# A change to a kernel

A Trainium2 kernel in raw Bass. Each change is traced through the code before it is run; then its result is given, and at the end why.

## The inputs

From the reference program:

~~~python
D_MODEL = 1024
BATCH = 1
SEQ = 512
DEPTH = 2
GRID_W = 64
D_MIX = D_MODEL
ATTN_WIDTH = D_MIX // 2
SSD_WIDTH = D_MIX - ATTN_WIDTH
HEAD_DIM = 64
N_Q_HEADS = ATTN_WIDTH // HEAD_DIM
N_KV_HEADS = 2
KV_WIDTH = N_KV_HEADS * HEAD_DIM
Q_BLOCK = 128
ROPE_THETA = 10000.0
ROPE_AXIS_DIM = HEAD_DIM // 2
SSD_HEAD_DIM = 64
SSD_HEADS = SSD_WIDTH // SSD_HEAD_DIM
SSD_GROUPS = 2
D_STATE = 128
D_CONV = 5
CONV_PAD = D_CONV // 2
CHUNK = 128
CONV_CH = SSD_WIDTH + 2 * SSD_GROUPS * D_STATE
DT_MIN = 0.001
DT_MAX = 0.1
D_IN_PROJ = ATTN_WIDTH + 2 * KV_WIDTH + SSD_WIDTH + CONV_CH + 2 * SSD_HEADS
D_FF = -(-8 * D_MODEL // (3 * 256)) * 256
EPS = 1e-6
SWA_Q_HEADS = 8
SWA_KV_HEADS = 2
WINDOW = 128
BLOCK = 128
DIFF_HEADS = 4
DIFF_QK_DIM = 64
DIFF_V_DIM = 2 * DIFF_QK_DIM
D_FF_2 = ((8 * D_MODEL // 3 + 127) // 128) * 128
CONV_WIDTH = 3
NEG = -1e30
SWA_Q = SWA_Q_HEADS * HEAD_DIM
SWA_KV = SWA_KV_HEADS * HEAD_DIM
DIFF_Q = DIFF_HEADS * 2 * DIFF_QK_DIM
def setup_inputs(seed=0):
    out = dict(first_inputs(seed))
    for name, value in second_inputs(seed + 1).items():
        if name != "x":
            out[name + "_2"] = value
    return out
def setup_inputs(seed=0):
    import zlib
    import numpy as np
    out = dict(_drawn_inputs(seed))
    spreads = {}
    factors = {'q_norm_w': 8.0,
     'k_norm_w': 8.0,
     'norm_ffn_w': 2.749,
     'g_attn_2': 2.987,
     'qn_a_2': 8.0,
     'kn_a_2': 8.0,
     'sink_2': 8.0,
     'qn_b_2': 7.747,
     'kn_b_2': 8.0,
     'lk2_2': 4.905,
     'subln_2': 3.865,
     'g_ffn_2': 3.123,
     'conv_b_2': 4.474}
    for name, (base, spread) in spreads.items():
        noise = np.random.default_rng([zlib.crc32(name.encode()), seed]).standard_normal(out[name].shape)
        drawn = base * np.exp(spread * noise) if base else spread * noise
        out[name] = __import__('jax').numpy.asarray(drawn.astype(out[name].dtype))
    for name, factor in factors.items():
        out[name] = (out[name] * factor).astype(out[name].dtype)
    return out
~~~

## The kernel

This version passes the check below. Parts that the changes do not touch are left out, as marked.

~~~python
from contextlib import ExitStack
import numpy as np
import concourse.bass as bass
from concourse import mybir
F32 = mybir.dt.float32
F32R = mybir.dt.float32r
BF16 = mybir.dt.bfloat16
ALU = mybir.AluOpType
ACT = mybir.ActivationFunctionType
AX = mybir.AxisListType
P = 128
D_MODEL, SEQ, LAYERS = 1024, 512, 2
KT = D_MODEL // P
TB = SEQ // P
HD = 64
# ... lines 16 to 18 left out
COLS = 256
GW = KT * COLS
# ... lines 21 to 24 left out
FIRST = [0]
for _in in (IN_A, IN_A, IN_B, IN_B):
# ... lines 27 to 32 stand in the diff
A_MIX, A_FFN = 0, 8
A_CW, A_CB = 16, 56
A_SSDN = 64
A_QN, A_KN = 68, 132
A_DTB, A_ALOG, A_DSKIP = 196, 212, 228
A_FIN = 236
# ... lines 39 to 46 left out
C_ID, C_LE, C_GT, C_LT, C_GE, C_NLT, C_NGT = (i * P for i in range(7))
# ... lines 48 to 50 left out
NC = C_UNIT + 8
def build(nc, weights, params_a, params_b, consts, x_in, x_out):
    with ExitStack() as ctx:
        def sb(name, shape, dt=F32):
            return ctx.enter_context(nc.sbuf_tensor(name, shape, dt))
        def sem(name):
            return ctx.enter_context(nc.semaphore(name))
# ... lines 58 to 68 left out
        ones = sb("ones", [P, P])
# ... lines 70 to 84 left out
        tiny = sb("tiny", [P, 32])
        lam = sb("lam", [P, 8])
        cst = sb("cst", [P, NC])
        row_w = sb("row_w", [P, 2, P], F32R)
        row_v = sb("row_v", [P, 2, P], F32R)
# ... lines 90 to 93 left out
        mix = overlay(ctx, "space_mix", [("h_mix_hi", [P, KT, SEQ], F32R), ("h_mix_lo", [P, KT, SEQ], F32R)],
                      [(f"a_spare{n}", [P, SEQ], F32) for n in range(2 * KT)],
                      [(f"a_rank{n}", [P, SEQ], F32R) for n in range(2 * KT)])
        h_mix_hi, h_mix_lo = mix["h_mix_hi"], mix["h_mix_lo"]
        w_raw = [sb(f"w_raw{s}", [P, GW]) for s in range(2)]
        w_hi = [sb(f"w_hi{s}", [P, GW], F32R) for s in range(2)]
        w_lo = [sb(f"w_lo{s}", [P, GW], F32R) for s in range(2)]
        ident = cst[:, C_ID:C_ID + P]
        with ExitStack() as stage:
# ... lines 103 to 110 left out
            A |= overlay(
                stage, "space_a_temp",
                [("a_table", [P, 4, TB, HD], F32), ("a_pad0", [P, SEQ + 4], F32), ("a_pad1", [P, SEQ + 4], F32),
                 ("a_conv0", [P, SEQ], F32), ("a_conv1", [P, SEQ], F32), ("a_sqs", [P, 640], F32),
# ... lines 115 to 126 stand in the diff
                        [("b_qa", [P, TB, 512], F32), ("b_ka", [P, TB, 128], F32), ("b_squares2", [P, TB, 512], F32),
# ... lines 128 to 132 left out
            for n, shape, dt in (("b_va", [P, TB, 128], F32), ("b_vb", [P, TB, 512], F32),
                                 ("b_kd_hi", [P, 2, SEQ], F32R), ("b_kd_lo", [P, 2, SEQ], F32R)):
                B[n] = stage.enter_context(nc.sbuf_tensor(n, shape, dt))
# ... lines 136 to 149 left out
        banks = ctx.enter_context(nc.psum_tensor("bank", [P, 8, 512], F32))
        bank = [banks[:, j, :] for j in range(8)]
# ... lines 152 to 160 left out
        w_in = [sem(f"w_in{s}") for s in range(2)]
        w_hi_done = sem("w_hi_done")
        w_ready = sem("w_ready")
        bank_done = sem("bank_done")
# ... lines 165 to 199 left out
        dt_v, dt_s = sem("dt_v"), sem("dt_s")
        ac_ready, pfx_done, pfx_ready = sem("ac_ready"), sem("pfx_done"), sem("pfx_ready")
        st_in, st_done, st_ready = sem("st_in"), sem("st_done"), sem("st_ready")
# ... lines 203 to 210 stand in the diff
        def first_cols(k):
            return slice((k % 4) * GW // 4, (k % 4 + 1) * GW // 4)
        def done_with(g, half):
            return 2 * g + half + 1
# ... lines 215 to 239 left out
        def _(sp):
# ... lines 241 to 247 left out
            for g in range(2, TOTAL):
                sp.wait_ge(w_ready, g - 1)
                cols = slice(0, width_of(g))
                sp.dma_start(w_raw[g % 2][:, cols], weights[g][:, cols]).then_inc(w_in[g % 2], 16)
# ... lines 252 to 256 left out
        def _(act):
            def split_hi(g):
                s = g % 2
                act.wait_ge(w_in[s], 16 * (g // 2))
                act.wait_ge(bank_done, 2 * (g - 2) + 2)
                cols = slice(0, width_of(g))
                nc.scalar.activation(w_hi[s][:, cols], w_raw[s][:, cols], ACT.Copy).then_inc(w_hi_done, 1)
            def split_half(g, part):
                s = g % 2
                act.wait_ge(w_in[s], 16 * (g // 2))
                act.wait_ge(bank_done, 2 * (g - 2) + 2)
# ... lines 268 to 273 stand in the diff
                    act.wait_ge(x_arrived[tile - 24], 16)
                else:
                    act.wait_ge(x_ready, x_at(lay, tile))
            def norm_hi(hi, k, weight):
                nc.scalar.activation(hi[:, k, :], residual[:, k, :], ACT.Identity, scale=weight).then_inc(h_hi_done, 1)
# ... lines 279 to 283 left out
            def final_square(k):
# ... lines 285 to 287 left out
                nc.scalar.activation(out[:, :], residual[:, k, :], ACT.Square,
                                     scale=par_a[:, 0, A_FIN + k:A_FIN + k + 1]).then_inc(sq2_done, 1)
# ... lines 290 to 399 left out
            for lay in range(LAYERS):
# ... lines 401 to 426 left out
                def conv_middle(m):
# ... lines 428 to 433 left out
                    nc.scalar.activation(acc[:, :], pad[:, 2:SEQ + 2], ACT.Identity,
                                         bias=par[:, A_CB + m:A_CB + m + 1],
                                         scale=par[:, A_CW + 16 + m:A_CW + 17 + m]).then_inc(conv_mid, 1)
                def conv_act(m):
                    acc = A[f"a_conv{m % 2}"]
                    act.wait_ge(conv_out, 8 * lay + m + 1)
                    dst = acc[:, :] if m < 4 else A["a_bct"][:, m - 4, :]
                    nc.scalar.activation(dst, acc[:, :], ACT.Silu).then_inc(conv_silu, 1)
                def take_tile(m):
# ... lines 443 to 456 stand in the diff
                conv_middle(2)
# ... lines 458 to 475 left out
                for m in range(4):
# ... lines 477 to 503 stand in the diff
                def group_squares(c):
# ... lines 505 to 520 left out
                for i in range(20):
# ... lines 522 to 531 stand in the diff
                        pair_copy(lay, i - 2, 512, pts)
# ... lines 533 to 639 left out
        def _(dve):
            def split_lo(g):
                s = g % 2
                cols = slice(0, width_of(g))
                dve.wait_ge(w_hi_done, g + 1)
                nc.vector.tensor_tensor(w_lo[s][:, cols], w_raw[s][:, cols], w_hi[s][:, cols].bitcast(F32),
                                        ALU.subtract).then_inc(w_ready, 1)
# ... lines 647 to 833 left out
            for lay in range(LAYERS):
# ... lines 835 to 854 left out
                def conv_start(m):
# ... lines 856 to 858 left out
                    dve.wait_ge(bank_done, done_with(g, half))
# ... lines 860 to 862 left out
                def conv_taps(m):
                    pad, acc = A[f"a_pad{m % 2}"], A[f"a_conv{m % 2}"]
                    dve.wait_ge(conv_mid, 8 * lay + m + 1)
                    for tap in (0, 1, 3, 4):
                        last = nc.vector.scalar_tensor_tensor(acc[:, :], pad[:, tap:tap + SEQ],
                                                              par[:, A_CW + 8 * tap + m:A_CW + 8 * tap + m + 1], acc[:, :],
                                                              ALU.mult, ALU.add)
# ... lines 870 to 872 left out
# ... lines 873 to 878 stand in the diff
                                        par[:, A_DTB:A_DTB + 16].unsqueeze(1).to_broadcast([P, TB, 16]), ALU.add)
                dve.drain()
                nc.vector.scalar_tensor_tensor(dt[1], dt[0], -1.0, dt[0], ALU.mult, ALU.max).then_inc(dt_v, 1)
                split_lo(g0 + 5)
                rope_a(1)
# ... lines 884 to 895 stand in the diff
                conv_start(4)
                conv_taps(3)
                split_lo(g0 + 8)
# ... lines 899 to 903 left out
                split_lo(g0 + 9)
                rope_a(3)
                conv_taps(6)
# ... lines 907 to 950 stand in the diff
                        dve.wait_ge(st_done, 6 * lay + d + 1)
                    nc.vector.tensor_tensor(by_head((A_SF, A_SB)[d][j % 2]), by_head(A["a_x"][:, c, :]),
                                            over_dims(A["a_coef"][:, 32 * d + 8 * c:32 * d + 8 * c + 8]), ALU.mult).then_inc(st_in, 1)
                def state_step(j, d):
                    c = j if d == 0 else 3 - j
                    if j == 1 and d == 0:
                        dve.wait_ge(st_ready, 6 * lay + 2)
                    new, old = (A["a_state"][:, 3 * d + j - n, :] for n in range(2))
                    tot = pfx[:, 128 + 16 * c + 8 * d:128 + 16 * c + 8 * d + 8]
                    nc.vector.tensor_tensor(by_head(new), by_head(old), over_dims(tot), ALU.mult)
                    dve.drain()
# ... lines 962 to 981 stand in the diff
                    if c == 3:
                        dve.wait_ge(yn_done, 4 * lay + 1)
                    if c >= 1:
                        last = nc.vector.tensor_tensor(by_head(y), by_head(bank[2][:, :]), over_dims(pfx[:, 8 * c:8 * c + 8]), ALU.mult)
                    if c < 3:
                        last = nc.vector.tensor_tensor(by_head(sq[1][:, :] if c >= 1 else y), by_head(bank[3][:, :]),
                                                       over_dims(pfx[:, 96 + 8 * c:96 + 8 * c + 8]), ALU.mult)
                    last.then_inc(yi_free, 1)
                    dve.drain()
                    if 1 <= c < 3:
                        nc.vector.tensor_tensor(y, y, sq[1][:, :], ALU.add)
# ... lines 993 to 999 stand in the diff
                    y = A[f"a_y{c % 3}"][:, :]
                    if c == 2:
                        dve.wait_ge(z_done, lay + 1)
                    nc.vector.tensor_tensor(y, y, A["a_silu_z"][:, c, :], ALU.mult).then_inc(gn_in, 1)
                def y_var(c):
                    dve.wait_ge(gn_sq, 4 * lay + c + 1)
                    cols = tiny[:, 16 + 2 * c:18 + 2 * c]
                    nc.vector.tensor_scalar(cols, cols, 1.0 / 256, EPS, ALU.mult, ALU.add).then_inc(gn_var, 1)
                def take_gate():
                    dve.wait_ge(bank_done, done_with(g0 + 9, 1))
                    for t in (2, 3):
# ... lines 1011 to 1018 stand in the diff
                    turned_lo(m)
                for i in range(1, 19):
                    if i >= 5 and i % 4 == 1:
                        t = (i - 5) // 4
                        dve.wait_ge(e_done, 32 * lay + 8 * t + 8)
# ... lines 1024 to 1035 stand in the diff
                        normalise(lay, (i - 6) // 4, A["a_r"], A["a_on"])
                    if i >= 8 and i % 4 == 0:
                        out_lo(lay, (i - 8) // 4, A["a_on"], A["a_ot_hi"], A["a_ot_lo"])
                    if i in (16, 17):
# ... lines 1040 to 1075 stand in the diff
                gate_y(3)
# ... lines 1077 to 1251 left out
        def _(pool):
            nc.gpsimd.memset(neg_half[:, :], -0.5)
            pool.drain()
            def norm(n):
                for k in range(1, KT):
                    pool.wait_ge(sq_done, 8 * n + k + 1)
                    nc.gpsimd.tensor_tensor(sq_sum[:, :], sq_sum[:, :], sq[k % 2][:, :], ALU.add).then_inc(sum_done, 1)
                    if n == 2 * LAYERS:
                        pool.wait_ge(sq2_done, k + 1)
                        nc.gpsimd.tensor_tensor(silu[0][:, :], silu[0][:, :], up[k % 2][:, :], ALU.add).then_inc(sum2_done, 1)
# ... lines 1262 to 1266 left out
            def group_factors(lay, c):
                pool.wait_ge(gn_var, 4 * lay + c + 1)
                nc.gpsimd.tensor_tensor(tiny[:, 24 + 2 * (c % 2):26 + 2 * (c % 2)], tiny[:, 16 + 2 * c:18 + 2 * c],
# ... lines 1270 to 1288 stand in the diff
                                            cst[:, C_HEAD:C_HEAD + 4].unsqueeze(2).to_broadcast([P, 4, P]), ALU.mult).then_inc(rank_ready, 1)
                def by_unit(q, n):
                    nc.gpsimd.tensor_tensor(A_UNITS[q][n][:, :].rearrange("p (u s) -> p u s", s=P),
# ... lines 1292 to 1297 stand in the diff
                by_unit(0, 1)
                by_head_rows(1)
# ... lines 1300 to 1306 stand in the diff
                lay = l + LAYERS
                norm(2 * lay)
                for n, col in enumerate((0, None, 10, 18)):
# ... lines 1310 to 1319 left out
                def split_lo(g):
                    s = g % 2
                    pool.wait_ge(w_ready, g)
                    pool.wait_ge(w_hi_done, g + 1)
                    for n in range(4):
                        cols = slice(n * GW // 4, (n + 1) * GW // 4)
                        nc.gpsimd.tensor_tensor(w_lo[s][:, cols], w_raw[s][:, cols], w_hi[s][:, cols].bitcast(F32), ALU.subtract)
                    pool.drain().then_inc(w_ready, 1)
# ... lines 1328 to 1348 left out
        def _(pe):
# ... lines 1350 to 1356 left out
            def open_bank(j, g):
                if uses(j, g) > 0:
                    pe.wait_ge(bank_free[j], uses(j, g))
# ... lines 1360 to 1579 left out
            for lay in range(LAYERS):
# ... lines 1581 to 1591 left out
                for second in range(2):
                    enter(g0 + 2 + second)
                    for half in range(2):
# ... lines 1595 to 1600 stand in the diff
                        pe.wait_ge(xt_free, 6 * lay + m - 1)
# ... lines 1602 to 1617 left out
                for g in range(4):
# ... lines 1619 to 1629 stand in the diff
                        pair_half(g0 + 8, second, half, ahead=first_scores if second == 1 else None)
                        if second == 0:
                            turn_channels(4 + half)
# ... lines 1633 to 1638 stand in the diff
                                turn_query(m)
                turn_query(2)
                turn_query(3)
                def second_scores():
                    open_bank(0, g0 + 10)
                    open_bank(1, g0 + 10)
# ... lines 1645 to 1668 stand in the diff
                        pe.wait_ge(dec_ready, 16 * lay + u - 2)
                    q, n = u // 8, (u // 4) % 2
                    pe.wait_ge(rank_ready, 6 * lay + (2, 3, 5, 6)[u // 4])
                    mm(bank[j][:, :], id_bf[:, :], mask_bf[:, 2 * (u % 2), :].unsqueeze(1).to_broadcast([P, 4, P]), start=True, stop=False)
                    mm(bank[j][:, :], A_UNITS[q][n][:, (u % 4) * P:(u % 4 + 1) * P], A_ROWS[q][:, :], start=False, stop=True).then_inc(d_done, 1)
                def scores(c):
                    if c >= 1:
                        pe.wait_ge(sm_ready, 4 * lay + c)
                    ls = slice(c * P, (c + 1) * P)
                    for g in range(2):
                        at = 256 * (c % 2) + g * P
                        last = mm(bank[1][:, at:at + P], A["a_bct"][:, g, ls], A["a_bct"][:, 2 + g, ls], start=True, stop=True)
                    last.then_inc(sc_done, 1)
# ... lines 1682 to 1690 left out
                def carried(c):
                    if c == 0:
                        pe.wait_ge(st_ready, 6 * lay + 6)
                    else:
                        pe.wait_ge(yi_free, 4 * lay + c)
                    ls = slice(c * P, (c + 1) * P)
                    for dd, on in ((0, c >= 1), (1, c < 3)):
                        for g2 in range(2):
                            if on:
                                at = 3 * dd + (c - 1 if dd == 0 else 2 - c)
                                last = mm(bank[2 + dd][:, 256 * g2:256 * g2 + 256], A["a_bct"][:, 2 + g2, ls],
# ... lines 1702 to 1720 stand in the diff
                def last():
                    exponents(1)
                    scores(0)
# ... lines 1724 to 1754 stand in the diff
            for l in range(LAYERS):
                lay = l + LAYERS
                g0 = FIRST[lay]
# ... lines 1758 to 1880 left out
E_BANKS = (5, 6, 7)
ST_BANKS = (3, 2)
Y_BANKS = (0, 4)
# ... lines 1884 to 1892 left out
    cols = [p.astype(np.float32) for p in parts]
# ... lines 1894 to 1916 left out
    for kind, w, cols, rows in parts:
# ... lines 1918 to 1985 left out
~~~

## The check

Each version is built for the chip and then run in the instruction-level simulator with its race detector on. The run must end, and the outputs must be finite and agree with the reference within bounds. A version can fail by a data race, a semaphore race, a deadlock, NaN or inf, wrong values, a read of memory that it has not written, or a refusal by the build. The simulator fills memory that was never written with NaN and refuses most reads of bytes that still belong to an earlier tile.

## Change 1, to the kernel above

~~~diff
--- before.py
+++ after.py
@@ -27,6 +27,7 @@
     FIRST.append(FIRST[-1] + _in + QUARTERS + FFN_GROUPS)
 TOTAL = FIRST[-1]
 EPS = 1e-6
+SMALLEST = 1e-37
 NEG = -1e30
 HEADS, SSD_STATE = 8, 128
 RS = HEADS * HD
@@ -115,12 +116,13 @@
                  ("a_m1", [P, 640], F32)],
                 [(f"a_{n}", [P, 512], F32) for n in ("p00", "p01", "p10", "p11", "pt00", "pt01", "pt10", "pt11", "r", "on")],
                 [(f"a_{n}", [P, 512], F32) for n in
-                 ("e0", "e1", "e2", "mx0", "mx1", "sm0", "sm1", "y0", "y1", "y2")])
+                 ("e00", "e01", "e10", "e11", "sm", "mx0", "mx1", "y0", "y1", "y2")],
+                [("a_ahead", [P, 9 * 512], F32), ("a_logs", [P, 256], F32), ("a_lead", [P, 256], F32R)])
             spare = [mix[f"a_spare{n}"][:, :] for n in range(2 * KT)]
-            A_SUMS = spare[14]
-            A_LEAD, A_ROWS, A_UNITS = (mix["a_rank15"], [mix[f"a_rank{n}"] for n in (6, 7)],
+            A_SUMS, A_LOGS, A_LEAD = A["a_state"][:, 5, :], A["a_logs"], A["a_lead"]
+            A_ROWS, A_UNITS = ([mix[f"a_rank{n}"] for n in (6, 7)],
                                        [[mix[f"a_rank{n}"] for n in pair] for pair in ((14, 15), (3, 11))])
-            A_XF, A_XB, A_XD = ([spare[n] for n in pair] for pair in ((0, 8), (1, 9), (2, 10)))
+            A_XD = [spare[n] for n in (2, 10)]
             A_SF, A_SB = ([spare[n] for n in pair] for pair in ((4, 12), (5, 13)))
         with ExitStack() as stage:
             B = overlay(stage, "space_b_early",
@@ -203,8 +205,11 @@
         xc_ready, sm_ready = sem("xc_ready"), sem("sm_ready")
         sums_in, lead_ready, rows_ready, rank_ready = (sem(n) for n in ("sums_in", "lead_ready", "rows_ready", "rank_ready"))
         yi_free, yn_done = sem("yi_free"), sem("yn_done")
-        d_done, sc_done, dec_ready, m_ready, ym_done, yi_done, y_taken = (
-            sem(n) for n in ("d_done", "sc_done", "dec_ready", "m_ready", "ym_done", "yi_done", "y_taken"))
+        d_done, sc_done, dec_ready, ym_done, yi_done, y_taken = (
+            sem(n) for n in ("d_done", "sc_done", "dec_ready", "ym_done", "yi_done", "y_taken"))
+        m_ready, both_ready = sem("m_ready"), sem("both_ready")
+        logs_in = sem("logs_in")
+        w_hi_part = sem("w_hi_part")
         z_raw, z_done = sem("z_raw"), sem("z_done")
         gn_in, gn_sq, gn_var, gn_rs = (sem(n) for n in ("gn_in", "gn_sq", "gn_var", "gn_rs"))
         out_done = sem("out_done")
@@ -268,6 +273,14 @@
                 cols = slice(part * GW // 2, (part + 1) * GW // 2)
                 nc.scalar.activation(w_hi[s][:, cols], w_raw[s][:, cols], ACT.Copy)
                 if part == 1:
+                    act.drain().then_inc(w_hi_done, 1)
+            def split_quarter(lay, g, part):
+                s = g % 2
+                act.wait_ge(w_in[s], 16 * (g // 2))
+                act.wait_ge(bank_done, 2 * (g - 2) + 2)
+                cols = slice(part * GW // 4, (part + 1) * GW // 4)
+                nc.scalar.activation(w_hi[s][:, cols], w_raw[s][:, cols], ACT.Copy).then_inc(w_hi_part, 1)
+                if part == 3:
                     act.drain().then_inc(w_hi_done, 1)
             def wait_tile(lay, tile):
                 if lay < 0:
@@ -443,14 +456,35 @@
                     act.wait_ge(xt_done, 6 * lay + m + 1)
                     dst = A["a_x"][:, :, m * P:(m + 1) * P] if m < 4 else A["a_b"][:, :, (m - 4) * P:(m - 3) * P]
                     nc.scalar.activation(dst, bank[5 + m % 2][:, :].rearrange("p (t c) -> p t c", t=TB), ACT.Copy).then_inc(xt_free, 1)
-                act.wait_ge(dt_v, 2 * lay + 1)
+                act.wait_ge(dt_v, 3 * lay + 1)
                 nc.scalar.activation(A["a_dt"][:, 1, :], A["a_dt"][:, 1, :], ACT.Exp, scale=-1.0)
                 nc.scalar.activation(tiny[:, 0:16], par[:, A_ALOG:A_ALOG + 16], ACT.Exp).then_inc(dt_s, 1)
-                act.wait_ge(dt_v, 2 * lay + 2)
+                act.wait_ge(dt_v, 3 * lay + 2)
                 nc.scalar.activation(A["a_dt"][:, 3, :], A["a_dt"][:, 2, :], ACT.Ln).then_inc(dt_s, 1)
+                def step_logs():
+                    act.wait_ge(dt_v, 3 * lay + 3)
+                    act.wait_ge(sums_in, 2 * lay + 1)
+                    nc.scalar.activation(A["a_dt"][:, 4, :], A["a_dt"][:, 5, :], ACT.Ln)
+                    act.drain()
+                    nc.scalar.activation(A_LOGS[:, :].rearrange("p (q k n) -> p q k n", q=2, k=4)[:, :, 0:2, :],
+                                         A["a_dt"][:, 4, :].rearrange("p (q n) -> p q n", q=2).unsqueeze(2).to_broadcast([P, 2, 2, 32]),
+                                         ACT.Copy, scale=-1.0)
+                    act.drain().then_inc(logs_in, 1)
+                def prefix_decays():
+                    act.wait_ge(pfx_done, lay + 1)
+                    nc.scalar.activation(A["a_pfx"][:, :], bank[4][:, 0:192], ACT.Exp).then_inc(pfx_ready, 1)
+                    sums = bank[4][:, 192:448].rearrange("p (q l) -> p q l", l=P)
+                    lead = A_LEAD[:, :].rearrange("p (q l) -> p q l", l=P)
+                    nc.scalar.activation(lead[32:64], sums[32:64], ACT.Copy)
+                    nc.scalar.activation(lead[96:128], sums[96:128], ACT.Copy)
+                    nc.scalar.activation(row_v[64:96, :, :], sums[64:96], ACT.Copy)
+                    nc.scalar.activation(row_w[0:32, :, :], sums[0:32], ACT.Copy, scale=-1.0)
+                    act.drain().then_inc(lead_ready, 1)
                 conv_middle(0)
                 split_hi(g0 + 6)
+                step_logs()
                 conv_middle(1)
+                prefix_decays()
                 conv_act(0)
                 split_hi(g0 + 7)
                 conv_act(1)
@@ -477,27 +511,18 @@
                     turned_hi(m)
                 evict_z(0)
                 conv_act(7)
-                def prefix_decays():
-                    act.wait_ge(pfx_done, lay + 1)
-                    nc.scalar.activation(A["a_pfx"][:, :], bank[3][:, 0:192], ACT.Exp).then_inc(pfx_ready, 1)
-                    sums = bank[3][:, 192:448].rearrange("p (q l) -> p q l", l=P)
-                    lead = A_LEAD[:, 0:256].rearrange("p (q l) -> p q l", l=P)
-                    nc.scalar.activation(lead[32:64], sums[32:64], ACT.Copy)
-                    nc.scalar.activation(lead[96:128], sums[96:128], ACT.Copy)
-                    nc.scalar.activation(row_v[64:96, :, :], sums[64:96], ACT.Copy)
-                    nc.scalar.activation(row_w[0:32, :, :], sums[0:32], ACT.Copy, scale=-1.0)
-                    act.drain().then_inc(lead_ready, 1)
                 def decay(u):
+                    w, d = divmod(u, 2)
                     act.wait_ge(d_done, 16 * lay + u + 1)
-                    if u >= 3:
-                        act.wait_ge(m_ready, 16 * lay + u - 2)
-                    nc.scalar.activation(A[f"a_e{u % 3}"][:, :], bank[E_BANKS[u % 3]][:, :], ACT.Exp).then_inc(dec_ready, 1)
+                    if w >= 2:
+                        act.wait_ge(m_ready, 8 * lay + w - 1)
+                    nc.scalar.activation(A[f"a_e{w % 2}{d}"][:, :], bank[E_BANKS[u % 3]][:, :], ACT.Exp).then_inc(dec_ready, 1)
                 def take_scores(c):
                     act.wait_ge(sc_done, 4 * lay + c + 1)
                     if c >= 2:
-                        act.wait_ge(m_ready, 16 * lay + 4 * (c - 1))
+                        act.wait_ge(m_ready, 8 * lay + 2 * (c - 1))
                     at = 256 * (c % 2)
-                    nc.scalar.activation(A[f"a_sm{c % 2}"][:, 0:256], bank[1][:, at:at + 256], ACT.Copy).then_inc(sm_ready, 1)
+                    nc.scalar.activation(A["a_sm"][:, at:at + 256], bank[1][:, at:at + 256], ACT.Copy).then_inc(sm_ready, 1)
                 def first_state(d):
                     act.wait_ge(st_done, 6 * lay + d + 1)
                     nc.scalar.activation(A["a_state"][:, 3 * d, :], bank[ST_BANKS[d]][:, :], ACT.Copy).then_inc(st_ready, 1)
@@ -522,10 +547,8 @@
                     if i == 1:
                         for m in (4, 5):
                             turned_hi(m)
-                    if i == 4:
-                        prefix_decays()
-                    if i in (6, 8):
-                        split_hi(g0 + 7 + i // 2)
+                    if 4 <= i < 12:
+                        split_quarter(lay, g0 + 9 + i // 4, i % 4)
                     if i < 16:
                         pair_exp(lay, i, 0, 512, probs)
                     if 2 <= i < 18:
@@ -873,6 +896,45 @@
                 dt = [A["a_dt"][:, j, :] for j in range(7)]
                 def turned_lo(m):
                     tile_lo(m, 10 * lay, h_mix_hi[:, m, :], h_mix_lo[:, m, :])
+                def finish_dt():
+                    nc.vector.tensor_scalar(dt[4], dt[2], -1.0, None, ALU.add)
+                    dve.drain()
+                    nc.vector.tensor_scalar(dt[5], dt[4], 0.0, None, ALU.is_equal)
+                    dve.drain()
+                    nc.vector.tensor_tensor(dt[4], dt[4], dt[5], ALU.add)
+                    dve.drain()
+                    nc.vector.reciprocal(dt[6], dt[4])
+                    dve.wait_ge(dt_s, 2 * lay + 2)
+                    nc.vector.tensor_tensor(dt[3], dt[3], dt[5], ALU.add)
+                    dve.drain()
+                    nc.vector.tensor_tensor(dt[3], dt[3], dt[6], ALU.mult)
+                    dve.drain()
+                    nc.vector.tensor_tensor(dt[3], dt[3], dt[1], ALU.mult)
+                    dve.drain()
+                    nc.vector.scalar_tensor_tensor(dt[2], dt[0], 0.0, dt[3], ALU.max, ALU.add)
+                    dve.drain()
+                    nc.vector.tensor_scalar(dt[5], dt[2], SMALLEST, None, ALU.max).then_inc(dt_v, 1)
+                    nc.vector.scalar_tensor_tensor(dt[0].rearrange("p (c j) -> p c j", c=TB), dt[2].rearrange("p (c j) -> p c j", c=TB), -1.0,
+                                                   tiny[:, 0:16].unsqueeze(1).to_broadcast([P, TB, 16]), ALU.mult, ALU.mult).then_inc(ac_ready, 1)
+                pfx = A["a_pfx"]
+                dtv = dt[2].rearrange("p (c j) -> p c j", c=TB)
+                def by_head(tile):
+                    return tile.rearrange("p (h d) -> p h d", d=HD)
+                def over_dims(cols):
+                    return cols.unsqueeze(2).to_broadcast([P, 8, HD])
+                def state_coefs():
+                    dve.wait_ge(pfx_ready, lay + 1)
+                    for d in range(2):
+                        nc.vector.tensor_tensor(A["a_coef"][:, 32 * d:32 * d + 32].rearrange("p (c h) -> p c h", c=TB), dtv[:, :, 8 * d:8 * d + 8],
+                                                pfx[:, 32 + 32 * d:64 + 32 * d].rearrange("p (c h) -> p c h", c=TB), ALU.mult)
+                    dve.drain()
+                def remainder_rows():
+                    dve.wait_ge(lead_ready, lay + 1)
+                    sums = bank[4][:, 192:448].rearrange("p (q l) -> p q l", l=P)
+                    lead = A_LEAD[:, :].rearrange("p (q l) -> p q l", l=P).bitcast(F32)
+                    nc.vector.tensor_tensor(row_w[32:64, :, :], lead[32:64], sums[32:64], ALU.subtract)
+                    nc.vector.tensor_tensor(row_v[96:128, :, :], sums[96:128], lead[96:128], ALU.subtract)
+                    dve.drain().then_inc(rows_ready, 1)
                 rope_a(0)
                 dve.wait_ge(hsq_done, 8 * lay + 8)
                 nc.vector.tensor_tensor(dt[0].rearrange("p (t j) -> p t j", t=TB), dt[0].rearrange("p (t j) -> p t j", t=TB),
@@ -884,12 +946,15 @@
                 dve.wait_ge(dt_s, 2 * lay + 1)
                 nc.vector.tensor_scalar(dt[2], dt[1], 1.0, None, ALU.add).then_inc(dt_v, 1)
                 conv_start(0)
+                finish_dt()
                 rope_a(2)
                 conv_start(1)
                 split_lo(g0 + 6)
                 conv_taps(0)
                 conv_start(2)
                 conv_taps(1)
+                remainder_rows()
+                state_coefs()
                 split_lo(g0 + 7)
                 conv_start(3)
                 conv_taps(2)
@@ -907,44 +972,6 @@
                 conv_taps(7)
                 for m in range(4):
                     turned_lo(m)
-                def finish_dt():
-                    nc.vector.tensor_scalar(dt[4], dt[2], -1.0, None, ALU.add)
-                    dve.drain()
-                    nc.vector.tensor_scalar(dt[5], dt[4], 0.0, None, ALU.is_equal)
-                    dve.drain()
-                    nc.vector.tensor_tensor(dt[4], dt[4], dt[5], ALU.add)
-                    dve.drain()
-                    nc.vector.reciprocal(dt[6], dt[4])
-                    dve.wait_ge(dt_s, 2 * lay + 2)
-                    nc.vector.tensor_tensor(dt[3], dt[3], dt[5], ALU.add)
-                    dve.drain()
-                    nc.vector.tensor_tensor(dt[3], dt[3], dt[6], ALU.mult)
-                    dve.drain()
-                    nc.vector.tensor_tensor(dt[3], dt[3], dt[1], ALU.mult)
-                    dve.drain()
-                    nc.vector.scalar_tensor_tensor(dt[2], dt[0], 0.0, dt[3], ALU.max, ALU.add)
-                    dve.drain()
-                    nc.vector.scalar_tensor_tensor(dt[0].rearrange("p (c j) -> p c j", c=TB), dt[2].rearrange("p (c j) -> p c j", c=TB), -1.0,
-                                                   tiny[:, 0:16].unsqueeze(1).to_broadcast([P, TB, 16]), ALU.mult, ALU.mult).then_inc(ac_ready, 1)
-                pfx = A["a_pfx"]
-                dtv = dt[2].rearrange("p (c j) -> p c j", c=TB)
-                def by_head(tile):
-                    return tile.rearrange("p (h d) -> p h d", d=HD)
-                def over_dims(cols):
-                    return cols.unsqueeze(2).to_broadcast([P, 8, HD])
-                def state_coefs():
-                    dve.wait_ge(pfx_ready, lay + 1)
-                    for d in range(2):
-                        nc.vector.tensor_tensor(A["a_coef"][:, 32 * d:32 * d + 32].rearrange("p (c h) -> p c h", c=TB), dtv[:, :, 8 * d:8 * d + 8],
-                                                pfx[:, 32 + 32 * d:64 + 32 * d].rearrange("p (c h) -> p c h", c=TB), ALU.mult)
-                    dve.drain()
-                def remainder_rows():
-                    dve.wait_ge(lead_ready, lay + 1)
-                    sums = bank[3][:, 192:448].rearrange("p (q l) -> p q l", l=P)
-                    lead = A_LEAD[:, 0:256].rearrange("p (q l) -> p q l", l=P).bitcast(F32)
-                    nc.vector.tensor_tensor(row_w[32:64, :, :], lead[32:64], sums[32:64], ALU.subtract)
-                    nc.vector.tensor_tensor(row_v[96:128, :, :], sums[96:128], lead[96:128], ALU.subtract)
-                    dve.drain().then_inc(rows_ready, 1)
                 def state_operand(j, d):
                     c = j if d == 0 else 3 - j
                     if j == 2:
@@ -962,20 +989,21 @@
                     dve.wait_ge(st_done, 6 * lay + 2 * j + d + 1)
                     nc.vector.tensor_tensor(new, new, bank[ST_BANKS[d]][:, :], ALU.add)
                     dve.drain().then_inc(st_ready, 1)
-                def chunk_operand(c, n):
-                    dst = (A_XF, A_XB, A_XD)[n][c % 2]
-                    w = (dtv[:, c, 0:8], dtv[:, c, 8:16], par[:, A_DSKIP:A_DSKIP + 8])[n]
-                    if n == 2 and c >= 2:
-                        dve.wait_ge(ym_done, 16 * lay + 4 * (c - 1))
-                    nc.vector.tensor_tensor(by_head(dst), by_head(A["a_x"][:, c, :]), over_dims(w), ALU.mult).then_inc(xc_ready, 1)
-                def mixer(u):
-                    c, (g, d) = u // 4, divmod(u % 4, 2)
-                    dve.wait_ge(dec_ready, 16 * lay + u + 1)
-                    if u >= 2:
-                        dve.wait_ge(ym_done, 16 * lay + u - 1)
+                def skip_operand(c):
+                    if c >= 2:
+                        dve.wait_ge(ym_done, 8 * lay + 2 * (c - 1))
+                    nc.vector.tensor_tensor(by_head(A_XD[c % 2]), by_head(A["a_x"][:, c, :]),
+                                            over_dims(par[:, A_DSKIP:A_DSKIP + 8]), ALU.mult).then_inc(xc_ready, 1)
+                def mixer(w):
+                    c, g = divmod(w, 2)
+                    dve.wait_ge(both_ready, 8 * lay + w + 1)
+                    if w >= 2:
+                        dve.wait_ge(ym_done, 8 * lay + w - 1)
                     dve.wait_ge(sm_ready, 4 * lay + c + 1)
-                    nc.vector.tensor_tensor(A[f"a_mx{u % 2}"][:, :].rearrange("p (h l) -> p h l", l=P), A[f"a_e{u % 3}"][:, :].rearrange("p (h l) -> p h l", l=P),
-                                            A[f"a_sm{c % 2}"][:, P * g:P * g + P].unsqueeze(1).to_broadcast([P, 4, P]), ALU.mult).then_inc(m_ready, 1)
+                    at = 256 * (c % 2) + P * g
+                    nc.vector.tensor_tensor(A[f"a_mx{w % 2}"][:, :].rearrange("p (h l) -> p h l", l=P),
+                                            A[f"a_e{w % 2}0"][:, :].rearrange("p (h l) -> p h l", l=P),
+                                            A["a_sm"][:, at:at + P].unsqueeze(1).to_broadcast([P, 4, P]), ALU.mult).then_inc(m_ready, 1)
                 def carried(c):
                     y = A[f"a_y{c % 3}"][:, :]
                     dve.wait_ge(yi_done, 4 * lay + c + 1)
@@ -993,7 +1021,7 @@
                         dve.drain()
                 def take_y(c):
                     y = A[f"a_y{c % 3}"][:, :]
-                    dve.wait_ge(ym_done, 16 * lay + 4 * c + 4)
+                    dve.wait_ge(ym_done, 8 * lay + 2 * c + 2)
                     nc.vector.tensor_tensor(y, y, bank[Y_BANKS[c % 2]][:, :], ALU.add).then_inc(y_taken, 1)
                     dve.drain()
                 def gate_y(c):
@@ -1011,8 +1039,14 @@
                         j = pair_bank(g0 + 8, t)
                         nc.vector.tensor_scalar(A["a_silu_z"][:, t, :], bank[j][:, :], rstd[:, t:t + 1], None, ALU.mult).then_inc(bank_free[j], 1)
                     dve.drain().then_inc(z_raw, 1)
+                def split_lo_quarter(g, n):
+                    s, part = g % 2, n % 4
+                    cols = slice(part * GW // 4, (part + 1) * GW // 4)
+                    dve.wait_ge(w_hi_part, n + 1)
+                    nc.vector.tensor_tensor(w_lo[s][:, cols], w_raw[s][:, cols], w_hi[s][:, cols].bitcast(F32), ALU.subtract)
+                    if part == 3:
+                        dve.drain().then_inc(w_ready, 1)
                 pts = pair_tiles(A, "a_pt")
-                finish_dt()
                 pair_max(lay, 0)
                 take_gate()
                 for m in (4, 5):
@@ -1024,12 +1058,8 @@
                         nc.vector.reciprocal(recip[:, 8 * t:8 * t + 8], denom[:, 8 * t:8 * t + 8]).then_inc(recip_ready, 1)
                     if i < 16:
                         pair_max(lay, i)
-                    if i == 4:
-                        remainder_rows()
-                    if i in (6, 8):
-                        split_lo(g0 + 7 + i // 2)
-                    if i == 9:
-                        state_coefs()
+                    if 5 <= i < 13:
+                        split_lo_quarter(g0 + 10 + (i - 5) // 4, 8 * lay + i - 5)
                     if 2 <= i < 18:
                         pair_copy(lay, i - 2, 512, pts)
                     if i >= 6 and i % 4 == 2:
@@ -1040,36 +1070,29 @@
                         state_operand(i - 16, 0)
                         state_operand(i - 16, 1)
                 dve.wait_ge(qk_raw, 5 * lay + 5)
-                for n in range(3):
-                    chunk_operand(0, n)
-                for u in range(16):
-                    c, v = divmod(u, 4)
-                    if v == 0 and c >= 1:
-                        dve.drain()
-                    mixer(u)
-                    if u == 0:
+                skip_operand(0)
+                for w in range(8):
+                    c, v = divmod(w, 2)
+                    mixer(w)
+                    if w == 0:
                         state_step(1, 0)
                         state_operand(2, 0)
-                    if u == 1:
                         state_step(1, 1)
                         state_operand(2, 1)
+                        skip_operand(1)
+                    if w == 1:
+                        state_step(2, 0)
+                        state_step(2, 1)
                         out_lo(lay, 3, A["a_on"], A["a_ot_hi"], A["a_ot_lo"])
-                    if u == 2:
-                        state_step(2, 0)
-                    if u == 3:
-                        state_step(2, 1)
-                    if c >= 1:
-                        if v == 0:
-                            carried(c - 1)
-                        if v == 1:
-                            take_y(c - 1)
-                        if v == 2:
-                            gate_y(c - 1)
-                    if u in (8, 12):
+                    if c >= 1 and v == 0:
+                        carried(c - 1)
+                        take_y(c - 1)
+                    if c >= 1 and v == 1:
+                        gate_y(c - 1)
+                    if w in (4, 6):
                         y_var(c - 2)
-                    if c < 3:
-                        if v >= 1:
-                            chunk_operand(c + 1, v - 1)
+                    if 1 <= c < 3 and v == 1:
+                        skip_operand(c + 1)
                 carried(3)
                 y_var(2)
                 take_y(3)
@@ -1270,19 +1293,23 @@
                                         neg_half[:, 0:2], ALU.pow).then_inc(gn_rs, 1)
             for lay in range(LAYERS):
                 norm(2 * lay)
-                for t in range(TB):
+                def query_factors(t):
                     pool.wait_ge(hvar_ready, 4 * lay + t + 1)
                     nc.gpsimd.tensor_tensor(head_rs[:, t, 0:10], ssq[:, t, 0:10], neg_half[:, 0:10], ALU.pow).then_inc(hrs_ready, 1)
-                pool.wait_ge(bank_done, done_with(FIRST[lay] + 9, 1))
+                query_factors(0)
                 nc.gpsimd.memset(A_SUMS, 0.0)
+                nc.gpsimd.memset(A_LOGS[:, :], 0.0)
+                pool.drain().then_inc(sums_in, 1)
+                query_factors(1)
+                query_factors(2)
                 pool.wait_ge(ac_ready, lay + 1)
-                pool.drain()
                 for n in range(4):
                     q, d = divmod(n, 2)
                     to = A_SUMS[:, n * P:(n + 1) * P].rearrange("p (k c j) -> p k c j", k=4, c=2)[:, :, :, 8 * d:8 * d + 8]
                     of = A["a_dt"][:, 0, 32 * q:32 * q + 32].rearrange("p (c j) -> p c j", c=2)[:, :, 8 * d:8 * d + 8]
                     nc.gpsimd.tensor_copy(to, of.unsqueeze(1).to_broadcast([P, 4, 2, 8]))
                 pool.drain().then_inc(sums_in, 1)
+                query_factors(3)
                 def by_head_rows(q):
                     nc.gpsimd.tensor_tensor(A_ROWS[q][:, :].rearrange("p (h l) -> p h l", l=P),
                                             row_v[:, q, :].bitcast(F32).unsqueeze(1).to_broadcast([P, 4, P]),
@@ -1292,6 +1319,7 @@
                                             row_w[:, q, :].bitcast(F32).unsqueeze(1).to_broadcast([P, 4, P]),
                                             cst[:, C_UNIT + 4 * n:C_UNIT + 4 * n + 4].unsqueeze(2).to_broadcast([P, 4, P]),
                                             ALU.mult).then_inc(rank_ready, 1)
+                pool.wait_ge(bank_done, done_with(FIRST[lay] + 9, 1))
                 pool.wait_ge(rows_ready, lay + 1)
                 by_head_rows(0)
                 by_unit(0, 0)
@@ -1300,7 +1328,15 @@
                 pool.wait_ge(s_done, 32 * lay + 32)
                 by_unit(1, 0)
                 by_unit(1, 1)
-                for c in range(TB):
+                def both_sides(w):
+                    pool.wait_ge(dec_ready, 16 * lay + 2 * w + 2)
+                    e, e_back = A[f"a_e{w % 2}0"][:, :], A[f"a_e{w % 2}1"][:, :]
+                    nc.gpsimd.tensor_tensor(e, e, e_back, ALU.add).then_inc(both_ready, 1)
+                for w in range(8):
+                    both_sides(w)
+                    if w in (4, 6):
+                        group_factors(lay, (w - 4) // 2)
+                for c in (2, 3):
                     group_factors(lay, c)
                 norm(2 * lay + 1)
             for l in range(LAYERS):
@@ -1595,6 +1631,20 @@
                         pair_half(g0 + 2, second, half, width=KVD)
                         if second == 0 and half == 0:
                             broadcast(2 * lay)
+                def prefix_sums():
+                    pe.wait_ge(ac_ready, lay + 1)
+                    ac = A["a_dt"][:, 0, :].rearrange("p (c j) -> p c j", c=TB)
+                    for n, (mask, d) in enumerate(((C_LE, 0), (C_GT, 0), (C_LT, 1), (C_GE, 1))):
+                        mm(bank[4][:, 32 * n:32 * n + 32], cst[:, mask:mask + P], ac[:, :, 8 * d:8 * d + 8], start=True, stop=True)
+                    mm(bank[4][:, 128:192], ones[:, :], A["a_dt"][:, 0, :], start=True, stop=True)
+                    pe.wait_ge(sums_in, 2 * lay + 2)
+                    pe.wait_ge(logs_in, lay + 1)
+                    for q in range(2):
+                        at = bank[4][:, 192 + q * P:192 + (q + 1) * P]
+                        for d, mask in enumerate((C_LE, C_GE)):
+                            mm(at, A_SUMS[:, (2 * q + d) * P:(2 * q + d + 1) * P], cst[:, mask:mask + P], start=(d == 0), stop=False)
+                        last = mm(at, A_LOGS[:, q * P:(q + 1) * P], ident, start=False, stop=True)
+                    last.then_inc(pfx_done, 1)
                 def turn_channels(m):
                     pe.wait_ge(conv_silu, 8 * lay + m + 1)
                     if m >= 2:
@@ -1619,11 +1669,13 @@
                     enter(g0 + 4 + g)
                     for half in range(2):
                         feature_half(g0 + 4 + g, half, h_mix_hi, h_mix_lo, KT)
-                        if g == 2 and half == 0:
+                        if g == 2 and half == 1:
                             turn_channels(0)
                             turn_channels(1)
                         if g == 3:
                             turn_channels(2 + half)
+                    if g == 1:
+                        prefix_sums()
                 for second in range(2):
                     enter(g0 + 8 + second)
                     for half in range(2):
@@ -1633,6 +1685,8 @@
                         elif half == 0:
                             pe.wait_ge(rope_ready, 4 * lay + 4)
                             pe.wait_ge(xt_free, 6 * lay + 6)
+                            pe.wait_ge(pfx_ready, lay + 1)
+                            pe.wait_ge(rows_ready, lay + 1)
                             for m in range(2):
                                 turn_key(m)
                             for m in range(2):
@@ -1645,24 +1699,9 @@
                 def third_scores():
                     pe.wait_ge(t_free, base + 5)
                     open_bank(2, g0 + 10)
+                    open_bank(3, g0 + 10)
                 def fourth_scores():
                     pe.wait_ge(t_free, base + 6)
-                def prefix_sums():
-                    open_bank(3, g0 + 10)
-                    pe.wait_ge(ac_ready, lay + 1)
-                    ac = A["a_dt"][:, 0, :].rearrange("p (c j) -> p c j", c=TB)
-                    for n, (mask, d) in enumerate(((C_LE, 0), (C_GT, 0), (C_LT, 1), (C_GE, 1))):
-                        mm(bank[3][:, 32 * n:32 * n + 32], cst[:, mask:mask + P], ac[:, :, 8 * d:8 * d + 8], start=True, stop=True)
-                    mm(bank[3][:, 128:192], ones[:, :], A["a_dt"][:, 0, :], start=True, stop=True)
-                    pe.wait_ge(sums_in, lay + 1)
-                    for q in range(2):
-                        at = bank[3][:, 192 + q * P:192 + (q + 1) * P]
-                        for d, mask in enumerate((C_LE, C_GE)):
-                            last = mm(at, A_SUMS[:, (2 * q + d) * P:(2 * q + d + 1) * P], cst[:, mask:mask + P], start=(d == 0), stop=(d == 1))
-                    last.then_inc(pfx_done, 1)
-                def rows_taken():
-                    pe.wait_ge(pfx_ready, lay + 1)
-                    pe.wait_ge(rows_ready, lay + 1)
                 def exponents(u):
                     j = E_BANKS[u % 3]
                     if u >= 3:
@@ -1702,19 +1741,17 @@
                                           A["a_state"][:, at, 256 * g2:256 * g2 + 256], start=True, stop=True)
                     last.then_inc(yi_done, 1)
                 def skip_term(c):
-                    pe.wait_ge(xc_ready, 12 * lay + 3 * c + 3)
+                    pe.wait_ge(xc_ready, 4 * lay + c + 1)
                     if c >= 2:
                         pe.wait_ge(y_taken, 4 * lay + c - 1)
                     mm(bank[Y_BANKS[c % 2]][:, :], ident, A_XD[c % 2], start=True, stop=False, skip_group_check=True)
-                def y_products(u):
-                    c, v = divmod(u, 4)
-                    g, d = divmod(v, 2)
-                    pe.wait_ge(m_ready, 16 * lay + u + 1)
+                def y_products(w):
+                    c, g = divmod(w, 2)
+                    pe.wait_ge(m_ready, 8 * lay + w + 1)
                     for h in range(4):
-                        hh = 4 * g + h
-                        last = mm(bank[Y_BANKS[c % 2]][:, hh * HD:(hh + 1) * HD], A[f"a_mx{u % 2}"][:, h * P:(h + 1) * P],
-                                  (A_XF, A_XB)[d][c % 2][:, hh * HD:(hh + 1) * HD], start=False, stop=(d == 1),
-                                  skip_group_check=True)
+                        cols = slice((4 * g + h) * HD, (4 * g + h + 1) * HD)
+                        last = mm(bank[Y_BANKS[c % 2]][:, cols], A[f"a_mx{w % 2}"][:, h * P:(h + 1) * P],
+                                  A["a_x"][:, c, cols], start=False, stop=True, skip_group_check=True)
                     last.then_inc(ym_done, 1)
                 def last_but_one():
                     exponents(0)
@@ -1724,31 +1761,33 @@
                 pair_attention(lay, False, query_rows, key_rows,
                                lambda g, b: A["a_v"][:, b, g * HD:(g + 1) * HD], False,
                                pair_tiles(A, "a_p"), pair_tiles(A, "a_pt"),
-                               {1: second_scores, 2: third_scores, 3: fourth_scores, 4: prefix_sums, 5: rows_taken, 17: last_but_one, 18: last}, {})
+                               {1: second_scores, 2: third_scores, 3: fourth_scores, 17: last_but_one, 18: last}, {})
                 exponents(2)
                 pe.wait_ge(r_taken, 4 * lay + 4)
                 states(0, 0)
                 states(0, 1)
                 skip_term(0)
-                for u in range(16):
-                    c, v = divmod(u, 4)
-                    if u + 3 < 16:
-                        exponents(u + 3)
-                    if u == 0:
+                for w in range(8):
+                    c, v = divmod(w, 2)
+                    if w < 7:
+                        exponents(2 * w + 3)
+                    if w < 6:
+                        exponents(2 * w + 4)
+                    if w == 0:
                         states(1, 0)
                         states(1, 1)
-                    if u == 2:
+                    if w == 1:
                         states(2, 0)
                         states(2, 1)
-                    if v == 2 and c < 3:
+                    if v == 1 and c < 3:
                         scores(c + 1)
-                    if u in (4, 7, 11, 14):
-                        carried((4, 7, 11, 14).index(u))
+                    if w in (2, 3, 5, 7):
+                        carried((2, 3, 5, 7).index(w))
                     if v == 0 and c >= 1:
                         skip_term(c)
-                    if u == 1:
+                    if w == 0:
                         pe.wait_ge(o_free, 4 * lay + 4)
-                    y_products(u)
+                    y_products(w)
                 pe.wait_ge(dec_ready, 16 * lay + 16)
                 w_out(lay, g0 + IN_A, base, 6, A["a_ot_hi"], A["a_ot_lo"], A["a_silu_z"], yn_done, 4 * lay + 4, (yi_free, 4 * lay + 4))
                 feed_forward(lay)
~~~

### Trace

1. Hunks in order.
- SMALLEST is added. The third temp list becomes e00..e11, sm, mx0, mx1, y0..y2. A fourth list adds a_ahead, a_logs, a_lead. A_SUMS moves to a_state row 5, and A_XF/A_XB go.
- New semaphores: both_ready, logs_in, w_hi_part.
- ACT: split_quarter, dt_v counted 3 per layer, step_logs, prefix_decays moved early onto bank 4, decay and take_scores reindexed.
- DVE: finish_dt, state_coefs and remainder_rows move early; skip_operand; an 8-trip mixer; quarter splits.
- Pool: sums_in twice per layer, query_factors interleaved, both_sides, group_factors placed among them.
- PE: prefix_sums after g==1 on bank 4, turn_channels(0,1) at half 1, open_bank(3) in hook 2, an 8-trip product loop.

2. Overlay offsets in 4-byte columns. List one: 1024+516+516+512+512+640+640 = 4360. Lists two and three: 5120. List four: 4608+256+256 = 5120. The space does not grow. a_logs and a_lead occupy 4608..5119, above 4360, so pads, tables and conv buffers do not touch them. They share bytes with a_on and y2. a_on is first written by normalise at i=6; DVE ran remainder_rows, the last reader of a_lead, before its attention loop. PE's read of a_logs precedes pfx_done, then lead_ready, then DVE. Closed.

3. Do the new list-three places meet live attention tiles? e11 sits on p11, sm on pt00, mx0 on pt01, mx1 on pt10. decay(3) waits d_done of exponents(3), issued after all attention on PE; matmuls complete in order. sm is written after `sc_done`, issued in hook 18; pt00 has the same parity as pt01, where sm0 was. mixer(0) needs sm_ready, hence the same point. mixer(1) needs dec_ready 4, hence exponents(3). Ordered.

4. The maths of the logs. A_LOGS holds -ln(dt) in k=0,1 of each q and zeros elsewhere. `mm(at, A_LOGS[...], ident, start=False, stop=True)` adds A_LOGS[l, m] to row m, so bands 0..63 hold cum - ln dt. row_w takes the negative in 0:32, and lead minus sums in 32:64, giving -cum + ln dt on the source side. row_v uses bands 64..127, which got no logs. The exponential therefore carries dt[s] for its own direction, since the 32 columns (2 chunks by 2 directions by 8 heads) match dt's layout. Adding the two directions and multiplying once by the scores, then by raw a_x, equals the old sum. ln(1e-37) is about -85, finite.

5. dt chain, layer 0. DVE gives dt_v 1, then 2, then conv_start(0), then finish_dt, waiting dt_s 2. ACT issues that Ln before conv_middle(0), so no cycle. finish_dt's third dt_v is on the max write of dt[5]; `act.wait_ge(dt_v, 3 * lay + 3)` matches. dt[4] is rewritten by ACT after DVE's drained reads. ACT drains between Ln and Copy. Layer 1: 4, 5, 6. Closed.

6. Pool against ACT and PE. The memset drain makes sums_in 1, waited by step_logs; the copies' drain makes 2, waited by PE. query_factors(2) needs hvar_ready 3, from rope_a(1), which precedes finish_dt; the copies wait for ac_ready, which finish_dt gives. query_factors(3) comes after and only serves rope_a(3). At layer 1 the values are 3 and 4. No early satisfaction, as one engine increments in order.

7. Could early prefix_sums deadlock? PE, after g0+5, waits logs_in. ACT reaches it after conv_middle(0) and split_hi(g0+6), which needs its weights in w_in and, from PE, only bank_done of g0+4. ACT then does conv_middle(1), needing conv_start(1) of g0+4 half 1, then prefix_decays. DVE before remainder_rows needs split_hi(g0+6), conv_mid 1 and 2, and conv_start(2) of g0+5 half 0: all given. split_lo(g0+7) follows ACT's split_hi(g0+7). PE enters g0+6 with its weights ready. turn_channels(0) at g==2 half 1 needs conv_act(0), (1), which need bank_done only to g0+5. No cycle.

8. Bank 4 without open_bank: who touched it last? The feature_half and pair bank maps are left out. The readers in this phase end before PE's `pe.wait_ge(pfx_ready, lay + 1)` and `rows_ready` waits ahead of turn_key. If the broadcast used bank 4, DVE's read of it in norm_bc precedes ac_ready. Nothing printed shows a clash. a_state and a_coef are allocated in left-out lines, so where they lie is likewise not visible.

9. Quarter splits. i=4..7 gives g0+10 parts 0..3, i=8..11 gives g0+11. DVE i=5..12 waits w_hi_part 1..8, layer 1: 9..16. ACT issues each one trip earlier. w_hi_done and w_ready still rise once per group. Both engines drain at the last part. `bank_done` on ACT protects w_lo transitively.

10. Eight-trip loop. w=0: PE exponents(3), (4) need dec_ready 1, 2; states(1,*); y_products(0) needs m_ready 1, from both_sides(0), dec 2. decay(4) needs m_ready 1; decay(6) needs 2, matching buffers e{w%2}. Pool's read of e_{w}1 precedes both_ready, then m_ready. w=1: states(2,*) after DVE's operands of w=0, exponents(6) needs dec 4. w=2: carried(0) needs st_ready 6 from DVE w=1. w=3: carried(1) needs yi_free 1. w=5: yi_free 2 from DVE w=4. w=7: yi_free 3 from DVE w=6. skip_term(2) at w=4 needs xc_ready 3, from w=3, and y_taken 1, from w=2. skip_operand(3) waits ym_done 4. take_y(c) waits 2c+2. All counts agree: m_ready, both_ready and ym_done are 8 per layer, xc_ready 4.

11. Pool group_factors(0) at w==4 follows both_sides(4); y_var(0) follows mixer(4). No cycle there. scores(1) now comes behind exponents(6), needing decay(3). ACT's placement of take_scores and the y normalisation is left out; a placement before decay(3) would hang, and this cannot be read.

12. Removed `dve.drain()` at v==0: carried and take_y each drain after writing y, and gate_y's y is not touched again by DVE before yn_done. The mixer's inputs come from ACT and Pool, through waits. The removed m_ready and xc_ready multiples have no printed leftover.

13. Operand legality: Pool touches only SBUF; F32 matmul operands pair with F32; DVE's `max` with None takes a form already used with `add` and `is_equal`. open_bank(3) at hook 2 follows take_gate on DVE, which precedes its loop.

14. Weighing: no printed fault. The riskiest new access is PE's write of bank 4 after g0+5, closed before it by ac_ready and after it by the pfx_ready and rows_ready waits. The residue is ACT's hidden ordering. A pass is forecast.

Verdict before the run: it passes the check (chance of passing: 75 in 100).

### Result

The version passed the check. It also gave the right result on a Trainium2 chip.

## Why change 1 passed

A near version read memory that it had not written, or went out of bounds:

~~~text
RuntimeError: Attempt to read data for sbuf tensor a_pt10 (id: 103) accessed memory that's potentially conflicting with
  - a_sm (line 65, 
~~~

From that version to this one:

~~~diff
--- before.py
+++ after.py
@@ -117,5 +117,5 @@
                 [(f"a_{n}", [P, 512], F32) for n in ("p00", "p01", "p10", "p11", "pt00", "pt01", "pt10", "pt11", "r", "on")],
                 [(f"a_{n}", [P, 512], F32) for n in
-                 ("e00", "e01", "e10", "e11", "mx0", "mx1", "sm", "y0", "y1", "y2")],
+                 ("e00", "e01", "e10", "e11", "sm", "mx0", "mx1", "y0", "y1", "y2")],
                 [("a_ahead", [P, 9 * 512], F32), ("a_logs", [P, 256], F32), ("a_lead", [P, 256], F32R)])
             spare = [mix[f"a_spare{n}"][:, :] for n in range(2 * KT)]
~~~

The tightest place is the reuse of the attention tiles by the mixer, while the last attention product is still due. Each name in the third list shares 512 columns with the name at the same position in the second. In this version `a_sm` is fifth and lies on `a_pt00`; `a_mx0` lies on `a_pt01` and `a_mx1` on `a_pt10`.

ACT's `take_scores(0)` may write `a_sm` once `sc_done` has risen (its place in ACT's stream is left out), and `scores(0)` is issued in hook 18, inside `pair_attention`. The last pair, number 15, is odd. Likely its products, which read `a_pt1x`, come after that hook (the body of `pair_attention` is left out). On the same reading of the names, the even tiles had their last use in pair 14.

In the near version `sm` is seventh, on `a_pt10`. Its message names a read of `a_pt10` conflicting with `a_sm`: the early score copy claimed bytes that attention still had to read. The message does not name the reading instruction; likely it is a PE product.

`a_mx1` may lie on `a_pt10`, because `mixer(1)` waits for `both_ready` 2. That needs `dec_ready` 4, and `exponents(3)` is issued after `pair_attention`. The rule comes from the code's overlay and from the check: shared bytes may be rewritten only after the old name's last read.

The trace in hindsight. The forecast was right. Step 3 decided it: it put `sm` on `a_pt00`, traced its writer to hook 18 and noted the even parity of the old `sm0` place, and it tied `mixer(1)` to `exponents(3)`. It did not say why an odd tile would fail. Step 14 named bank 4 as the riskiest access, while the near version broke at `a_sm`. Steps 3, 7, 8, 11, 12 and 13 rested partly on left-out lines. For this version the pass settles the doubts on the simulator: bank 4's earlier users, the place of `take_scores` on ACT, and leftover waits. The correct chip result is separate evidence.

To carry over. When names in an overlay are reordered or resized, pair each new name with the old one at its offset, and compare the new name's earliest write with the old name's last read, above all where the write starts from a hook inside the phase that still reads.
